# A change to a kernel

A Trainium2 kernel in raw Bass. Each change is traced through the code before it is run; then its result is given, and at the end why.

## The inputs

From the reference program:

~~~python
D_MODEL = 1024
BATCH = 1
SEQ = 1024
DEPTH = 1
DEC_BATCH = 1
DEC_SEQ = 64
PAST_LEN = 128
CHUNK = 64
D_CONV = D_MODEL
CONV_W = 31
D_GMLP = D_MODEL
GMLP_CHUNK = 128
GMLP_GROUPS = 8
GMLP_GW = D_GMLP // GMLP_GROUPS
N_HEADS = 8
HEAD_DIM = 128
N_KV = 2
GQA_G = N_HEADS // N_KV
IDX_HEADS = 8
IDX_DIM = 64
TOPK_MAX = 256
Q_BLOCK = 128
D_FF = 4 * D_MODEL
N_BRANCH = 3
EPS = 1e-6
IN_SPLIT = (2 * D_CONV, 2 * D_GMLP, N_HEADS * HEAD_DIM, N_KV * HEAD_DIM, N_KV * HEAD_DIM,
            IDX_HEADS * IDX_DIM, IDX_DIM, IDX_HEADS, N_BRANCH * D_MODEL)
IN_COLS = 2 * D_CONV + 2 * D_GMLP + N_HEADS * HEAD_DIM + 2 * N_KV * HEAD_DIM + IDX_HEADS * IDX_DIM + IDX_DIM + IDX_HEADS + N_BRANCH * D_MODEL
kernel_name = 'hybrid_stream_conv_gmlp_dsa_step'
_drawn_inputs = setup_inputs
def setup_inputs(seed: int = 0) -> dict:
    key = jax.random.key(seed)
    ks = iter(jax.random.split(key, 40))
    nrm = lambda shape, scale: scale * jax.random.normal(next(ks), shape, jnp.float32)
    D = D_MODEL
    return {
        'x_prompt': nrm((BATCH, SEQ, D), 1.0),
        'x_sample': nrm((DEC_BATCH, DEC_SEQ, D), 1.0),
        'c_prompt': nrm((BATCH, D), 1.0),
        'c_sample': nrm((DEC_BATCH, D), 1.0),
        'cache_k': nrm((DEPTH, DEC_BATCH, PAST_LEN, N_KV, HEAD_DIM), 1.0),
        'cache_v': nrm((DEPTH, DEC_BATCH, PAST_LEN, N_KV, HEAD_DIM), 1.0),
        'cache_kidx': nrm((DEPTH, DEC_BATCH, PAST_LEN, IDX_DIM), 1.0),
        'cache_conv': nrm((DEPTH, DEC_BATCH, CONV_W - 1, D_CONV), 0.5),
        'w_ada': nrm((DEPTH, D, 6 * D), 0.5 * D ** -0.5),
        'b_ada': nrm((DEPTH, 6 * D), 0.1),
        'g_norm1': 1.0 + nrm((DEPTH, D), 0.05),
        'w_in': nrm((DEPTH, D, IN_COLS), D ** -0.5),
        'w_dw': nrm((DEPTH, CONV_W, D_CONV), CONV_W ** -0.5),
        'b_dw': nrm((DEPTH, D_CONV), 0.02),
        'ln_c_g': 1.0 + nrm((DEPTH, D_CONV), 0.05),
        'ln_c_b': nrm((DEPTH, D_CONV), 0.02),
        'w_pa': nrm((DEPTH, D_CONV, D), D_CONV ** -0.5),
        'ln_v_g': 1.0 + nrm((DEPTH, D_GMLP), 0.05),
        'ln_v_b': nrm((DEPTH, D_GMLP), 0.02),
        'w_s': nrm((DEPTH, GMLP_GROUPS, GMLP_CHUNK, GMLP_CHUNK), GMLP_CHUNK ** -0.5),
        'b_s': 1.0 + nrm((DEPTH, GMLP_GROUPS, GMLP_CHUNK), 0.1),
        'w_pb': nrm((DEPTH, D_GMLP, D), D_GMLP ** -0.5),
        'g_q': 1.0 + nrm((DEPTH, HEAD_DIM), 0.05),
        'g_k': 1.0 + nrm((DEPTH, HEAD_DIM), 0.05),
        'w_pc': nrm((DEPTH, N_HEADS * HEAD_DIM, D), (N_HEADS * HEAD_DIM) ** -0.5),
        'w_o': nrm((DEPTH, D, D), D ** -0.5),
        'g_norm2': 1.0 + nrm((DEPTH, D), 0.05),
        'w_1': nrm((DEPTH, D, D_FF), D ** -0.5),
        'b_1': nrm((DEPTH, D_FF), 0.02),
        'w_2': nrm((DEPTH, D_FF, D), D_FF ** -0.5),
        'b_2': nrm((DEPTH, D), 0.02),
    }
def setup_inputs(seed=0):
    import zlib
    import numpy as np
    out = dict(_drawn_inputs(seed))
    spreads = {}
    factors = {'cache_k': 3.787,
     'cache_v': 2.789,
     'b_dw': 8.0,
     'ln_c_g': 8.0,
     'ln_c_b': 32.914,
     'ln_v_b': 2.909,
     'b_s': 4.396,
     'g_q': 8.0,
     'b_1': 6.128,
     'b_2': 47.329,
     'g_norm2': 3.456}
    for name, (base, spread) in spreads.items():
        noise = np.random.default_rng([zlib.crc32(name.encode()), seed]).standard_normal(out[name].shape)
        drawn = base * np.exp(spread * noise) if base else spread * noise
        out[name] = __import__('jax').numpy.asarray(drawn.astype(out[name].dtype))
    for name, factor in factors.items():
        out[name] = (out[name] * factor).astype(out[name].dtype)
    return out
~~~

## The kernel

This version passes the check below. Parts that the changes do not touch are left out, as marked.

~~~python
from contextlib import ExitStack
import concourse.bass as bass
from concourse import mybir
ALU = mybir.AluOpType
ACT = mybir.ActivationFunctionType
AX_X = mybir.AxisListType.X
F32 = mybir.dt.float32
F32R = mybir.dt.float32r
I32 = mybir.dt.int32
P = 128
D = 1024
KT = D // P
SEQ, DEC, PAST = 1024, 64, 128
TT = SEQ // P
CH = 3
CW = 364
NT = CH * CW
TOK = SEQ + DEC
CONV_W = 31
HIST = CONV_W - 1
APW = HIST + SEQ + HIST + DEC
CONV_N = APW - HIST
H, DH, NKV, G = 8, 128, 2, 4
IH, IDIM = 8, 64
CHUNK = 64
TOPK, TOPK_S = 256, 48
NKEY = SEQ + PAST + DEC
EPS = 1e-6
BIG = 1.0e30
LOW = -3.0e38
# ... lines 31 to 33 left out
C_VAL, C_GATE, C_U, C_V = 0, D, 2 * D, 3 * D
# ... lines 35 to 37 left out
C_QI = C_VV + NKV * DH
C_KI = C_QI + IH * IDIM
KIW = IDIM + IH
# ... lines 41 to 53 stand in the diff
N_MLP = N_WO + KT
GT = FG + KT
R_GN1, R_BDW, R_LCG, R_LCB, R_LVG, R_LVB, R_GN2, R_B2 = (KT * i for i in range(8))
R_B1 = 8 * KT
R_GQ = R_B1 + FF // P
R_GK = R_GQ + 1
# ... lines 60 to 65 stand in the diff
for _t in STILES:
    SOFF[_t] = sum(WIDTH[u] for u in STILES if u < _t)
SW = sum(WIDTH[t] for t in STILES)
NS = len(STILES)
BITS = 31
def kcol(t):
    return SEQ if t == TT else 0
def rows(t):
    return DEC if t == TT else P
def wait(eng, sem, value):
    if isinstance(value, int) and value <= 0:
        return
    eng.wait_ge(sem, value)
class Order:
    def __init__(self, eng, sem):
        self.eng, self.sem, self.n = eng, sem, 0
    def mark(self, ins):
        self.n += 1
        ins.then_inc(self.sem, 1)
    def settle(self):
        self.eng.wait_ge(self.sem, self.n)
def hybrid_stream_step(nc, x_prompt, x_sample, c_prompt, c_sample, cache_k, cache_v, cache_kidx, cache_conv,
# ... lines 88 to 91 left out
    with ExitStack() as ctx:
        def sem(name):
            return ctx.enter_context(nc.semaphore(name))
        base = 16640
        at = [base]
        def put(name, shape, dt=F32, offset=None):
            size = 4
            for s in shape[1:]:
                size *= s
            if offset is None:
                offset = at[0]
                at[0] += (size + 31) // 32 * 32
            return nc.alloc_sbuf_tensor_at(name, shape, dt, offset=offset)
        o_xa = at[0]
# ... lines 106 to 112 stand in the diff
        score = put("score", [P, SW])
        o_ap = at[0]
        apad = put("apad", [P, KT, APW])
        xT = put("xT", [P, KT, NT], offset=o_ap)
        qiT = put("qiT", [P, IH * IDIM // P, NT], offset=o_ap)
        kiT = put("kiT", [P, NKEY], offset=o_ap + 4 * (IH * IDIM // P) * NT)
        zT = put("zT", [P, KT, NT], offset=o_ap)
        probs1 = put("probs1", [P, G, SEQ], offset=o_ap)
        kT = put("kT", [P, NKV, NKEY])
        vtok = put("vtok", [P, TT + 2, NKV * DH])
        at[0] = max(at[0], o_b + 8 * KT * NT)
        raw = put("raw", [P, 2, KT, P])
        whi = put("whi", [P, 2, KT, P], F32R)
        wlo = put("wlo", [P, 2, KT, P], F32R)
        st = put("st", [P, 5, (TT + 1) * P])
# ... lines 128 to 133 stand in the diff
        o_q1 = at[0]
# ... lines 135 to 140 stand in the diff
        mod = put("mod", [P, 2, MODS])
        gain1 = put("gain1", [P, 2, KT])
        gain2 = put("gain2", [P, 2, KT])
        b2g = put("b2g", [P, 2, KT])
# ... lines 145 to 148 left out
        gq = put("gq", [P, 1])
        one = put("one", [P, 1])
        ones_row = put("ones_row", [1, P])
        bs_row = put("bs_row", [1, KT, P], offset=o_q1)
# ... lines 153 to 161 left out
        ri = put("ri", [P, H])
        assert at[0] <= nc.sbuf_usable_end, at[0]
        acc = ctx.enter_context(nc.psum_tensor("acc", [P, 2, CH, 512], F32))
# ... lines 165 to 170 stand in the diff
        m_d = nc.dram_tensor("m_d", [KT, P, NT], F32).ap()
        w_load = [sem("w_load0"), sem("w_load1")]
        w_hi, w_split = sem("w_hi"), sem("w_split")
        prod = sem("prod")
        ev_act = sem("ev_act")
        ev_dve = sem("ev_dve")
        o_dve, o_pool = sem("o_dve"), sem("o_pool")
        par_ld, par_tr, par_ok = sem("par_ld"), sem("par_tr"), sem("par_ok")
        ones_ok, iota_ok, dist_ok = sem("ones_ok"), sem("iota_ok"), sem("dist_ok")
# ... lines 180 to 186 stand in the diff
        kc_ld, kc_tr, kc_ev = sem("kc_ld"), sem("kc_tr"), sem("kc_ev")
        cv_ld = sem("cv_ld")
        ws_ld, ws_tr, ws_eva, ws_evd, ws_ok = (sem(n) for n in ("ws_ld", "ws_tr", "ws_eva", "ws_evd", "ws_ok"))
        bs_ld = sem("bs_ld")
        sc_mm, sc_relu, sc_add = sem("sc_mm"), sem("sc_relu"), sem("sc_add")
        mask_ok = sem("mask_ok")
        srch = sem("srch")
        glu_done = sem("glu_done")
        hist_ld, hist_tr, hist_ok = sem("hist_ld"), sem("hist_tr"), sem("hist_ok")
        conv_ch, conv_ok = sem("conv_ch"), sem("conv_ok")
        gate_st = [sem("gate_st0"), sem("gate_st1")]
        qk_mm, qk_rt, qk_ri, qk_ok = sem("qk_mm"), sem("qk_rt"), sem("qk_ri"), sem("qk_ok")
        kv_tr, kv_ev, k_out, q_st, out_dma = sem("kv_tr"), sem("kv_ev"), sem("k_out"), sem("q_st"), sem("out_dma")
# ... lines 200 to 204 left out
        vg_ch, vg_ok, vg_tr, vg_ev = sem("vg_ch"), sem("vg_ok"), sem("vg_tr"), sem("vg_ev")
# ... lines 206 to 217 left out
        win = w_in[0].rearrange("(k p) c -> p k c", p=P)
        v_pa, v_pb, v_pc, v_o, v_1 = (w[0].rearrange("(k p) c -> p k c", p=P) for w in (w_pa, w_pb, w_pc, w_o, w_1))
        v_2 = w_2[0].rearrange("(g k p) c -> g p k c", p=P, k=FG)
        v_ada = w_ada[0].rearrange("(k p) c -> p k c", p=P)
        x_rows = [x_prompt[0, t * P:(t + 1) * P, :] for t in range(TT)] + [x_sample[0]]
        def stage(i, n=NT, p=P):
            return st[0:p, i, 0:n]
        def chunks(ap):
            return ap.rearrange("p (c n) -> p c n", c=CH)
        def product(s, m=P):
            return acc[0:m, s, :, 0:CW]
# ... lines 229 to 232 left out
        def flat(ap, n):
            return ap.rearrange("p (c n) -> p c n", n=n)
# ... lines 235 to 241 left out
        SCORES = [(t, c, min(512, WIDTH[t] - c), h) for t in STILES for c in range(0, WIDTH[t], 512)
                  for h in range(IH)]
        NSC = len(SCORES)
# ... lines 245 to 261 left out
        def _(sp):
# ... lines 263 to 270 left out
            sp.dma_start(st[0:CONV_W, 3, 0:D], w_dw[0]).then_inc(par_ld, 16)
            def load_x(t):
                if t >= 3:
                    sp.wait_ge(x_tr, 2 * (t - 3) + 2)
# ... lines 275 to 288 stand in the diff
            load_w(N_KI, win[:, :, C_KI:C_KI + KIW], 0, KIW)
            load_w(N_QI, win[:, :, C_QI:C_QI + P], N_QI % 2)
            sp.wait_ge(x_eva, TT + 1)
            sp.wait_ge(x_evd, TT + 1)
            sp.wait_ge(ones_ok, 6)
            sp.dma_start(xT_d, xT[:, :, :]).then_inc(xs_d, 16)
# ... lines 295 to 312 stand in the diff
            load_run(N_WO, v_o, KT)
            with sp.Fori(0, NG) as g:
# ... lines 315 to 327 left out
        def _(pool):
            own = Order(pool, o_pool)
            own.mark(nc.gpsimd.memset(ident[:, :], 0.0))
            nc.gpsimd.memset(mean_d[:, :], 1.0 / D).then_inc(ones_ok, 1)
            nc.gpsimd.memset(mean_h[:, :], 1.0 / DH).then_inc(ones_ok, 1)
            nc.gpsimd.memset(ones_row[:, :], 1.0).then_inc(ones_ok, 1)
# ... lines 334 to 341 stand in the diff
            def split_tile(n, count, s, m=P, k=KT):
                pool.wait_ge(w_load[s], 16 * count)
                wait(pool, prod, n - 1)
                part = raw[:, s, 0:k, 0:m]
                nc.gpsimd.tensor_tensor(whi[:, s, 0:k, 0:m], part, one[:, 0:1].unsqueeze(2).broadcast_to([P, k, m]),
                                        ALU.mult).then_inc(w_hi, 1)
                pool.wait_ge(w_hi, n + 1)
                nc.gpsimd.tensor_tensor(wlo[:, s, 0:k, 0:m], part, whi[:, s, 0:k, 0:m].bitcast(F32),
                                        ALU.subtract).then_inc(w_split, 1)
            def split_pair(n0, i, j):
                split_tile(2 * i + (n0 + j), i + ((n0 + j) // 2 + 1), (n0 + j) % 2)
# ... lines 353 to 359 left out
            lo_parts(xa, 0)
            split_tile(2, 2, 0)
            pool.wait_ge(ws_eva, 1)
# ... lines 363 to 370 stand in the diff
                for j in range(2):
                    split_pair(N_GLU + 2, i, j)
                pool.wait_ge(ev_act, 2 * i + (N_GLU + 2))
                nc.gpsimd.tensor_tensor(apad[:, bass.ds(i, 1), HIST:HIST + SEQ], st[:, 2:3, 0:SEQ],
# ... lines 375 to 383 stand in the diff
                part = probs(a, h)
                nc.gpsimd.tensor_scalar(part, part, ri[0:part.shape[0], i % H:i % H + 1], None, ALU.mult).then_inc(pr_ok, 1)
            for b, (n0, x) in enumerate(((N_PC + 2, xb), (N_PB + 2, xa))):
# ... lines 387 to 418 left out
        @block.scalar
        def _(act):
# ... lines 421 to 428 stand in the diff
                nc.scalar.activation(xT[:, 0:4, P * t:P * t + r],
                                     aux[:, 0, 0:4 * r].rearrange("p (k n) -> p k n", k=4), ACT.Copy).then_inc(x_eva, 1)
# ... lines 431 to 444 left out
            act.dma_start(st[:, 3, 0:D].rearrange("p (g j) -> p g j", g=KT),
                          w_s[0].rearrange("g i j -> i g j")).then_inc(ws_ld, 16)
# ... lines 447 to 453 stand in the diff
            nc.scalar.activation(wmT[:, 4:8, :], flat(aux[:, 1, :], P), ACT.Copy).then_inc(ws_eva, 1)
            act.wait_ge(xs_d, 16)
            for j in range(IH * IDIM // P):
                act.wait_ge(prod, N_QI + j + 1)
                nc.scalar.activation(chunks(qiT[:, j, :]), product((N_QI + j) % 2), ACT.Copy).then_inc(ev_act, 1)
            act.wait_ge(kw_ev, 4)
# ... lines 460 to 493 stand in the diff
                nc.scalar.activation(chunks(stage(0)), product(s), ACT.Copy)
                nc.scalar.activation(chunks(stage(1)), product(s), ACT.Square).then_inc(ev_act, 1)
                for c in range(CH):
                    act.wait_ge(qk_mm, CH * idx + (c + 1))
# ... lines 498 to 505 left out
            for j in range(NKV):
                n = N_KV + NKV + j
                act.wait_ge(prod, n + 1)
                act.wait_ge(qk_ok, NKV)
# ... lines 510 to 517 stand in the diff
                for j in range(2):
                    qk_tile(2 * i + (N_Q + j), (N_Q + j) % 2, 2 * i + (NKV + j))
                    act.wait_ge(qk_ok, 2 * i + (NKV + j + 1))
# ... lines 521 to 526 stand in the diff
                    wait(act, ln_mm, first + max(k - 1, 0))
                    nc.scalar.activation(stage(k % 2), src[:, k, 0:NT], ACT.Square).then_inc(ln_sq, 1)
# ... lines 529 to 531 left out
                nc.scalar.activation(chunks(stage(2)), product(0), ACT.Copy).then_inc(ln_mean, 1)
                act.wait_ge(ln_var, nth + 1)
                nc.scalar.activation(stage(4), stage(3), ACT.Sqrt, bias=eps[:, 0:1]).then_inc(ln_rt, 1)
# ... lines 535 to 540 stand in the diff
                    nc.scalar.activation(stage(j), stage(j), ACT.Silu, bias=par[:, bass.ds(2 * i + (R_LCB + j), 1)],
                                         scale=par[:, bass.ds(2 * i + (R_LCG + j), 1)]).then_inc(lnc_s, 1)
                    act.wait_ge(lnc_s, 2 * i + (j + 1))
                    act.dma_start(ya_d[bass.ds(2 * i + j, 1)].rearrange("a p n -> p (a n)"), stage(j)).then_inc(ya_st[j], 16)
# ... lines 545 to 547 left out
            act.dma_start(new_conv_p[0, 0], st[0:HIST, 4, 0:D]).then_inc(tl_st, 16)
            act.dma_start(new_conv_s[0, 0], st[0:HIST, 3, 0:D]).then_inc(tl_st, 16)
            with act.Fori(0, KT // 2) as i:
                for j in range(2):
# ... lines 552 to 570 stand in the diff
                            act.wait_ge(yb_ok, 2 * i + (j + 1))
                        nc.scalar.activation(st[:, 4, a:b], aux[:, (m + 1) % 2, 0:b - a], ACT.Copy).then_inc(mix_ev, 1)
# ... lines 573 to 672 left out
        def _(dve):
# ... lines 674 to 685 left out
            own.mark(nc.vector.tensor_scalar(gq[:, :], par[:, R_GQ:R_GQ + 1], float(DH) ** -0.5, None, ALU.mult))
            for t in range(TT + 1):
                dve.wait_ge(x_tr, 2 * t + 2)
# ... lines 689 to 704 stand in the diff
                for k in range(KT):
                    wait(dve, h_ok, KT * nth + k if k else 0)
                    step(nc.vector.tensor_tensor(stage(0), src[:, k, :], stage(3), ALU.mult))
                    wait(dve, h_lo, KT * nth + k - 1 if k > 1 else 0)
                    out = 1 + 3 * (k % 2)
                    for g, (a, b) in enumerate(((0, SEQ), (SEQ, NT))):
                        ins = nc.vector.tensor_scalar(st[:, out, a:b], st[:, 0, a:b], gain[:, g, k:k + 1],
# ... lines 712 to 731 left out
            nc.vector.tensor_copy(wmT[:, 0:4, :], flat(aux[:, 0, :], P)).then_inc(ws_evd, 1)
            dve.wait_ge(kc_tr, 1)
            nc.vector.tensor_copy(kT[:, :, SEQ:SEQ + PAST], flat(aux[:, 0, 0:2 * P], P)).then_inc(kc_ev, 1)
            dve.wait_ge(kw_ev, 4)
# ... lines 736 to 741 stand in the diff
                out = score_of(t)[:, c:c + w]
                part = st[0:rows(t), i % 2, 0:w]
                if h == 0:
                    nc.vector.tensor_scalar(out, part, wi[0:rows(t), t, h:h + 1], None, ALU.mult).then_inc(sc_add, 1)
# ... lines 746 to 758 left out
            PER_BIT = NS + 4
# ... lines 760 to 783 left out
            with dve.Fori(0, KT) as i:
# ... lines 785 to 799 left out
                for w in range(2, CONV_W):
                    link(nc.vector.scalar_tensor_tensor(conv, row[:, w:w + CONV_N], tap[:, w:w + 1], conv,
                                                        ALU.mult, ALU.add))
                link(nc.vector.scalar_tensor_tensor(conv, row[:, 0:CONV_N], tap[:, 0:1], conv, ALU.mult, ALU.add))
                nc.vector.tensor_scalar(row[:, 0:SEQ], conv[:, 0:SEQ], 1.0, None, ALU.mult)
# ... lines 805 to 839 stand in the diff
                step(nc.vector.scalar_tensor_tensor(chunks(stage(3)), product(1), 1.0, chunks(stage(3)),
                                                    ALU.mult, ALU.subtract))
# ... lines 842 to 888 left out
            def mix_pair(i):
                for j in range(2):
# ... lines 891 to 896 left out
                    nc.vector.tensor_scalar(stage(0), stage(0), par[:, bass.ds(2 * i + (R_LVG + j), 1)],
                                            par[:, bass.ds(2 * i + (R_LVB + j), 1)], ALU.mult, ALU.add).then_inc(vg_ok, 1)
                    wait(dve, gv_st, 16 * (2 * i + j))
                    wait(dve, mix_mm, 6 * i + 3 * j)
                    for m, (a, w, r) in enumerate(((0, 512, P), (512, 512, P), (SEQ, P, P))):
# ... lines 902 to 907 stand in the diff
                mix_pair(i)
            dve.wait_ge(gv_st, 16 * KT)
# ... lines 910 to 1001 left out
        def _(pe):
# ... lines 1003 to 1012 left out
            for t in range(TT + 1):
                r = rows(t)
                pe.wait_ge(x_ld[t % 3], 16 * (t // 3 + 1))
                for half, done in ((0, x_eva), (1, x_evd)):
                    wait(pe, done, t)
                    for k in range(4):
                        last = nc.tensor.transpose(aux[:, half, r * k:r * (k + 1)],
# ... lines 1020 to 1022 left out
            def square_sums(first):
                for k in range(KT):
                    pe.wait_ge(sq_ok, first + k + 1)
                    for c in range(CH):
                        last = nc.tensor.matmul(acc[:, 1, c, 0:CW], mean_d[:, :], st[:, k % 2, CW * c:CW * (c + 1)],
                                                start=(k == 0), stop=(k == KT - 1))
# ... lines 1029 to 1043 stand in the diff
                    for k in range(nk):
                        for p, (w, half) in enumerate(((whi, 0), (whi, 1), (wlo, 0))):
                            last = nc.tensor.matmul(acc[0:m, s, c, 0:CW], w[:, s, k, 0:m],
# ... lines 1047 to 1052 stand in the diff
                        wait(pe, evacuated, 2 * i + (base + j - 1))
                        gemm(2 * i + (n0 + j), (n0 + j) % 2, x)
                if base == 0:
                    pair(0)
                with pe.Fori(int(base == 0), count // 2) as i:
                    pair(i)
# ... lines 1059 to 1074 left out
            for half in range(2):
                for g in range(4):
                    last = nc.tensor.transpose(aux[:, half, P * g:P * (g + 1)],
# ... lines 1078 to 1080 left out
            for n in range(NKV):
                last = nc.tensor.transpose(aux[:, 0, P * n:P * (n + 1)], st[:, 4, P * (n + 1):P * (n + 2)], ident[:, :])
            last.then_inc(kc_tr, 1)
# ... lines 1084 to 1106 stand in the diff
                    if c < 2:
                        wait(pe, qk_rt, CH * idx)
                    else:
                        pe.wait_ge(qk_rt, CH * idx + 1)
# ... lines 1111 to 1114 left out
            def to_tokens(src, first, done):
                for m, (tiles, bank) in enumerate(((range(0, 4), 0), (range(4, 8), 1), ((TT,), 0))):
                    if m == 2:
                        pe.wait_ge(done, first + 1)
                    for q, t in enumerate(tiles):
# ... lines 1120 to 1126 stand in the diff
                if j:
                    pe.wait_ge(kv_ev, CH * j)
# ... lines 1129 to 1141 left out
            pe.wait_ge(kv_ev, CH * 2 * NKV)
            with pe.Fori(0, H // 2) as i:
                for j in range(2):
# ... lines 1145 to 1150 stand in the diff
                        nc.tensor.matmul(acc[:, 0, c, 0:CW], mean_d[:, :], src[:, k, CW * c:CW * (c + 1)],
                                         start=(k == 0), stop=(k == KT - 1))
                    pe.wait_ge(ln_sq, KT * nth + k + 1)
                    for c in range(CH):
                        last = nc.tensor.matmul(acc[:, 1, c, 0:CW], mean_d[:, :], st[:, k % 2, CW * c:CW * (c + 1)],
                                                start=(k == 0), stop=(k == KT - 1))
                    last.then_inc(ln_mm, 1)
# ... lines 1158 to 1164 stand in the diff
                for k in range(4):
                    last = nc.tensor.transpose(aux[0:HIST, m % 2, P * k:P * (k + 1)], ctail[:, 4 * (m % 2) + k, m // 2, :],
                                               ident[:, :])
                last.then_inc(tail_tr, 1)
# ... lines 1169 to 1175 stand in the diff
            pe.wait_ge(bs_ld, 16)
# ... lines 1177 to 1184 stand in the diff
                        last.then_inc(vg_tr, 1)
                    g = bass.ds(2 * i + j, 1)
# ... lines 1187 to 1295 left out
~~~

## The check

Each version is built for the chip and then run in the instruction-level simulator with its race detector on. The run must end, and the outputs must be finite and agree with the reference within bounds. A version can fail by a data race, a semaphore race, a deadlock, NaN or inf, wrong values, a read of memory that it has not written, or a refusal by the build. The simulator fills memory that was never written with NaN and refuses most reads of bytes that still belong to an earlier tile.

## Change 1, to the kernel above

~~~diff
--- before.py
+++ after.py
@@ -41,13 +41,13 @@
 C_GL = C_KI + KIW
 N_KI = 0
 N_QI = 1
-N_GLU = N_QI + IH * IDIM // P
+N_KV = N_QI + IH * IDIM // P
+N_Q = N_KV + 2 * NKV
+N_GLU = N_Q + H
 N_GATE = N_GLU + 2 * KT
-N_KV = N_GATE + 3 * KT
-N_Q = N_KV + 2 * NKV
-N_VG = N_Q + H
-N_U = N_VG + KT
-N_PC = N_U + KT
+N_U = N_GATE + 3 * KT
+N_VG = N_U + KT
+N_PC = N_VG + KT
 N_PB = N_PC + KT
 N_PA = N_PB + KT
 N_WO = N_PA + KT
@@ -60,6 +60,8 @@
 R_N = R_GK + 1
 M_SH1, M_SC1, M_G1, M_SH2, M_SC2, M_G2 = (KT * i for i in range(6))
 MODS = 6 * KT
+MOD1 = 2 * KT
+ADA1 = MOD1 // 2
 STILES = list(range(2, TT)) + [TT]
 WIDTH = [(t + 1) * P for t in range(TT)] + [PAST + DEC]
 SOFF = {}
@@ -106,7 +108,7 @@
         xa = put("xa", [P, 2, KT, NT], F32R)
         x1T = put("x1T", [P, KT, NT], offset=o_xa)
         xf = put("xf", [P, 2, FG, NT], F32R, offset=o_xa + 4 * KT * NT)
-        wada = put("wada", [P, 4, KT, 2 * P], offset=o_xa)
+        wada = put("wada", [P, ADA1, KT, 2 * P], offset=o_xa)
         o_b = at[0]
         xb = put("xb", [P, 2, KT, NT], F32R)
         at[0] = o_b
@@ -128,6 +130,7 @@
         ident = put("ident", [P, P])
         mean_d = put("mean_d", [P, P])
         mean_h = put("mean_h", [P, P])
+        o_dist = at[0]
         dist = put("dist", [P, SEQ])
         dist01 = put("dist01", [P, 3 * P])
         wmT = put("wmT", [P, KT, P])
@@ -135,6 +138,7 @@
         qt = put("qt", [P, H, P])
         qt2 = put("qt2", [P, H, P], offset=o_q1 - 4 * KT * P)
         kiwi = put("kiwi", [P, TT + 1, KIW], offset=o_q1)
+        wmod = [put(f"wmod{j}", [P, KT, P], offset=o) for j, o in enumerate((o_dist, o_q1))]
         par = put("par", [P, R_N])
         mod_b = put("mod_b", [P, MODS + 2 * KT])
         cT = put("cT", [P, 2, KT])
@@ -165,6 +169,7 @@
         aux = ctx.enter_context(nc.psum_tensor("aux", [P, 2, 512], F32))
         xT_d = nc.dram_tensor("xT_d", [P, KT, NT], F32).ap()
         gate_d = nc.dram_tensor("gate_d", [3 * KT, P, NT], F32).ap()
+        u_d = nc.dram_tensor("u_d", [KT, P, NT], F32).ap()
         q_d = nc.dram_tensor("q_d", [H, P, NT], F32).ap()
         ya_d = nc.dram_tensor("ya_d", [KT, P, NT], F32).ap()
         yb_d = nc.dram_tensor("yb_d", [KT, P, NT], F32).ap()
@@ -180,7 +185,9 @@
         x_ld = [sem(f"x_ld{i}") for i in range(3)]
         x_tr, x_eva, x_evd, xs_d = sem("x_tr"), sem("x_eva"), sem("x_evd"), sem("xs_d")
         silu_ok, ada_mm, mod_ok = sem("silu_ok"), sem("ada_mm"), sem("mod_ok")
-        ada_ld = [sem(f"ada_ld{i}") for i in range(4)]
+        ada_ld = [sem(f"ada_ld{s}") for s in range(ADA1)]
+        wmod_ld = [sem("wmod_ld0"), sem("wmod_ld1")]
+        u_ld = sem("u_ld")
         sq_ok, sq_mm, rt_ok = sem("sq_ok"), sem("sq_mm"), sem("rt_ok")
         h_ok, h_hi, h_lo = sem("h_ok"), sem("h_hi"), sem("h_lo")
         kw_tr, kw_ev, ki_ok = sem("kw_tr"), sem("kw_ev"), sem("ki_ok")
@@ -275,14 +282,10 @@
                 sp.dma_start(stage(t % 3, D, rows(t)), x_rows[t]).then_inc(x_ld[t % 3], 16)
             for t in range(3):
                 load_x(t)
-            for s in range(4):
+            for s in range(ADA1):
                 sp.dma_start(wada[:, s], v_ada[:, :, 2 * P * s:2 * P * (s + 1)]).then_inc(ada_ld[s], 16)
-            for t in range(3, TT + 1):
-                load_x(t)
-            with sp.Fori(1, MODS // 8) as i:
-                for s in range(4):
-                    sp.wait_ge(ada_mm, 4 * i + (s - 3))
-                    sp.dma_start(wada[:, s], v_ada[:, :, bass.ds((4 * i + s) * 2 * P, 2 * P)]).then_inc(ada_ld[s], 16)
+                if s < TT - 2:
+                    load_x(s + 3)
             def load_w(n, src, s, m=P, k=KT):
                 wait(sp, w_split, n - 1)
                 sp.dma_start(raw[:, s, 0:k, 0:m], src).then_inc(w_load[s], 16)
@@ -295,18 +298,34 @@
             sp.dma_start(vtok[:, TT, :], cache_v[0, 0].rearrange("j n d -> j (n d)")).then_inc(cv_ld, 16)
             for j in range(1, 4):
                 load_w(N_QI + j, win[:, :, C_QI + P * j:C_QI + P * (j + 1)], (N_QI + j) % 2)
-            with sp.Fori(0, KT) as i:
-                for j, col in enumerate((C_VAL, C_GATE)):
-                    load_w(N_GLU + 2 * i + j, win[:, :, bass.ds(P * i + col, P)], (N_GLU + j) % 2)
             def load_run(n0, view, count, col=0):
                 with sp.Fori(0, count // 2) as i:
                     for j in range(2):
                         load_w(n0 + 2 * i + j, view[:, :, bass.ds(2 * P * i + (col + P * j), P)], (n0 + j) % 2)
-            load_run(N_GATE, win, 3 * KT, C_GL)
+            def load_wmod(i, j):
+                if not isinstance(i, int) or i:
+                    sp.wait_ge(ada_mm, 2 * i + (ADA1 + j - 1))
+                sp.dma_start(wmod[j][:, :, :], v_ada[:, :, bass.ds(2 * P * i + (MOD1 + j) * P, P)]).then_inc(wmod_ld[j], 16)
+            def gate_pair(i):
+                for j in range(2):
+                    load_w(N_GATE + 2 * i + j, win[:, :, bass.ds(2 * P * i + (C_GL + P * j), P)], (N_GATE + j) % 2)
+                for j in range(2):
+                    load_wmod(i, j)
             load_run(N_KV, win, 2 * NKV, C_K)
             load_run(N_Q, win, H, C_Q)
+            with sp.Fori(0, KT) as i:
+                for j, col in enumerate((C_VAL, C_GATE)):
+                    load_w(N_GLU + 2 * i + j, win[:, :, bass.ds(P * i + col, P)], (N_GLU + j) % 2)
+            sp.wait_ge(out_dma, 32)
+            gate_pair(0)
+            with sp.Fori(1, 3 * KT // 2) as i:
+                gate_pair(i)
+            with sp.Fori(0, KT // 2) as i:
+                for j in range(2):
+                    load_w(N_U + 2 * i + j, win[:, :, bass.ds(2 * P * i + (C_U + P * j), P)], (N_U + j) % 2)
+                for j in range(2):
+                    load_wmod(i + 3 * KT // 2, j)
             load_run(N_VG, win, KT, C_V)
-            load_run(N_U, win, KT, C_U)
             load_run(N_PC, v_pc, KT)
             load_run(N_PB, v_pb, KT)
             load_run(N_PA, v_pa, KT)
@@ -334,8 +353,6 @@
             nc.gpsimd.memset(eps[:, :], EPS).then_inc(ones_ok, 1)
             nc.gpsimd.memset(one[:, :], 1.0)
             nc.gpsimd.memset(xT[:, :, TOK:NT], 0.0).then_inc(ones_ok, 1)
-            nc.gpsimd.iota(dist[:, :], pattern=[[-1, SEQ]], base=SEQ - P, channel_multiplier=1,
-                           allow_small_or_imprecise_dtypes=True).then_inc(iota_ok, 1)
             own.settle()
             nc.gpsimd.affine_select(out=ident[:, :], in_=ident[:, :], compare_op=ALU.not_equal, fill=1.0,
                                     base=0, pattern=[[-1, P]], channel_multiplier=1).then_inc(ones_ok, 1)
@@ -363,8 +380,9 @@
             pool.wait_ge(ws_evd, 1)
             nc.gpsimd.affine_select(out=wmT[:, :, :], in_=wmT[:, :, :], compare_op=ALU.is_ge, fill=0.0,
                                     base=0, pattern=[[0, KT], [1, P]], channel_multiplier=-1).then_inc(ws_ok, 1)
-            for n in range(3, N_GLU + 2):
-                split_tile(n, n // 2 + 1, n % 2)
+            with pool.Fori(0, (N_GLU - 1) // 2) as i:
+                for j in range(2):
+                    split_pair(3, i, j)
             pool.wait_ge(sc_mm, NSC)
             nc.gpsimd.memset(apad[:, :, 0:HIST], 0.0).then_inc(glu_done, 1)
             with pool.Fori(0, KT) as i:
@@ -375,9 +393,15 @@
                                         st[:, 3:4, 0:SEQ], ALU.mult)
                 nc.gpsimd.tensor_tensor(apad[:, bass.ds(i, 1), APW - DEC:APW], st[:, 2:3, SEQ:TOK],
                                         st[:, 3:4, SEQ:TOK], ALU.mult).then_inc(glu_done, 1)
-            with pool.Fori(0, (N_PC - N_GATE) // 2) as i:
+            with pool.Fori(0, (N_VG - N_GATE) // 2) as i:
                 for j in range(2):
                     split_pair(N_GATE + 2, i, j)
+            pool.wait_ge(ada_mm, ADA1 + MODS - MOD1)
+            nc.gpsimd.iota(dist[:, :], pattern=[[-1, SEQ]], base=SEQ - P, channel_multiplier=1,
+                           allow_small_or_imprecise_dtypes=True).then_inc(iota_ok, 1)
+            with pool.Fori(0, KT // 2) as i:
+                for j in range(2):
+                    split_pair(N_VG + 2, i, j)
             for i in range(len(ATT) * G):
                 a, h = divmod(i, G)
                 pool.wait_ge(rs_ok, i + 1)
@@ -421,8 +445,6 @@
             act.wait_ge(par_ok, 3)
             nc.scalar.activation(cT[:, :, :], mod_b[:, MODS:MODS + 2 * KT].rearrange("p (g k) -> p g k", g=2),
                                  ACT.Silu).then_inc(silu_ok, 1)
-            act.wait_ge(iota_ok, 1)
-            nc.scalar.activation(dist[:, :], dist[:, :], ACT.Abs).then_inc(dist_ok, 1)
             for t in range(TT + 1):
                 act.wait_ge(x_tr, 2 * t + 1)
                 r = rows(t)
@@ -447,7 +469,6 @@
             act.dma_start(st[:, 4, 0:IDIM], cache_kidx[0, 0]).then_inc(kc_ld, 16)
             act.dma_start(st[:, 4, IDIM:2 * IDIM], cache_kidx[0, 0]).then_inc(kc_ld, 16)
             act.dma_start(st[:, 4, P:3 * P], cache_k[0, 0].rearrange("j n d -> j (n d)")).then_inc(kc_ld, 16)
-            act.dma_start(st[0:HIST, 2, 0:D], cache_conv[0, 0]).then_inc(hist_ld, 16)
             act.wait_ge(prod, N_KI + 1)
             nc.scalar.activation(chunks(stage(0, NT, KIW)), product(0, KIW), ACT.Copy).then_inc(ev_act, 1)
             act.wait_ge(ws_tr, 2)
@@ -460,34 +481,6 @@
             act.dma_start(new_ki_p[0, 0].rearrange("(t p) c -> p t c", p=P), kiwi[:, 0:TT, 0:IDIM]).then_inc(out_dma, 16)
             act.dma_start(new_ki_s[0, 0], kiwi[0:DEC, TT, 0:IDIM]).then_inc(out_dma, 16)
             act.wait_ge(kw_tr, 3)
-            act.wait_ge(ki_ok, 1)
-            for i, (t, c, w, h) in enumerate(SCORES):
-                act.wait_ge(sc_mm, i + 1)
-                wait(act, sc_add, i - 1)
-                nc.scalar.activation(st[0:rows(t), i % 2, 0:w], aux[0:rows(t), i % 2, 0:w], ACT.Relu).then_inc(sc_relu, 1)
-            act.wait_ge(hist_tr, 1)
-            act.wait_ge(ws_tr, 2)
-            with act.Fori(0, KT) as i:
-                act.wait_ge(prod, 2 * i + (N_GLU + 1))
-                act.wait_ge(glu_done, i + 1)
-                nc.scalar.activation(chunks(stage(2)), product(N_GLU % 2), ACT.Copy).then_inc(ev_act, 1)
-                act.wait_ge(prod, 2 * i + (N_GLU + 2))
-                nc.scalar.activation(chunks(stage(3)), product((N_GLU + 1) % 2), ACT.Sigmoid).then_inc(ev_act, 1)
-            act.wait_ge(sc_add, NSC)
-            def gate_pair(i):
-                for j in range(2):
-                    act.wait_ge(prod, 2 * i + (N_GATE + 1 + j))
-                    wait(act, gate_st[j], 16 * i)
-                    nc.scalar.activation(chunks(stage(j)), product((N_GATE + j) % 2), ACT.Sigmoid).then_inc(ev_act, 1)
-                    act.wait_ge(ev_act, 2 * i + (N_GATE + 1 + j))
-                    act.dma_start(gate_d[bass.ds(2 * i + j, 1)].rearrange("a p n -> p (a n)"),
-                                  stage(j)).then_inc(gate_st[j], 16)
-            gate_pair(0)
-            with act.Fori(1, 3 * KT // 2) as i:
-                gate_pair(i)
-            for j in range(2):
-                act.wait_ge(gate_st[j], 16 * 3 * KT // 2)
-            act.wait_ge(glu_done, KT + 1)
             def qk_tile(n, s, idx):
                 act.wait_ge(prod, n + 1)
                 wait(act, qk_ok, idx)
@@ -510,8 +503,6 @@
                 wait(act, kv_tr, CH * (NKV + j) if j else 0)
                 nc.scalar.activation(chunks(stage(0)), product(n % 2), ACT.Copy).then_inc(ev_act, 1)
             act.wait_ge(kv_ev, CH * 2 * NKV)
-            act.wait_ge(out_dma, 32)
-            act.dma_start(bs_row[:, :, :], b_s[0:1]).then_inc(bs_ld, 16)
             act.dma_start(new_v_p[0, 0].rearrange("(t p) n d -> p t (n d)", p=P), vtok[:, 0:TT, :]).then_inc(out_dma, 16)
             act.dma_start(new_v_s[0, 0].rearrange("j n d -> j (n d)"), vtok[0:DEC, TT + 1, :]).then_inc(out_dma, 16)
             def query_pair(i):
@@ -521,6 +512,43 @@
                     act.dma_start(q_d[bass.ds(2 * i + j, 1)].rearrange("a p n -> p (a n)"), stage(4)).then_inc(q_st, 16)
             with act.Fori(0, H // 2) as i:
                 query_pair(i)
+            act.wait_ge(qk_ok, NKV + H)
+            act.dma_start(st[0:HIST, 2, 0:D], cache_conv[0, 0]).then_inc(hist_ld, 16)
+            for i, (t, c, w, h) in enumerate(SCORES):
+                act.wait_ge(sc_mm, i + 1)
+                wait(act, sc_add, i - 1)
+                nc.scalar.activation(st[0:rows(t), i % 2, 0:w], aux[0:rows(t), i % 2, 0:w], ACT.Relu).then_inc(sc_relu, 1)
+            act.wait_ge(hist_tr, 1)
+            act.wait_ge(ws_tr, 2)
+            with act.Fori(0, KT) as i:
+                act.wait_ge(prod, 2 * i + (N_GLU + 1))
+                act.wait_ge(glu_done, i + 1)
+                nc.scalar.activation(chunks(stage(2)), product(N_GLU % 2), ACT.Copy).then_inc(ev_act, 1)
+                act.wait_ge(prod, 2 * i + (N_GLU + 2))
+                nc.scalar.activation(chunks(stage(3)), product((N_GLU + 1) % 2), ACT.Sigmoid).then_inc(ev_act, 1)
+            act.wait_ge(sc_add, NSC)
+            def gate_pair(i):
+                for j in range(2):
+                    act.wait_ge(prod, 2 * i + (N_GATE + 1 + j))
+                    wait(act, gate_st[j], 16 * i)
+                    nc.scalar.activation(chunks(stage(j)), product((N_GATE + j) % 2), ACT.Sigmoid).then_inc(ev_act, 1)
+                    act.wait_ge(ev_act, 2 * i + (N_GATE + 1 + j))
+                    act.dma_start(gate_d[bass.ds(2 * i + j, 1)].rearrange("a p n -> p (a n)"),
+                                  stage(j)).then_inc(gate_st[j], 16)
+            gate_pair(0)
+            with act.Fori(1, 3 * KT // 2) as i:
+                gate_pair(i)
+            with act.Fori(0, KT // 2) as i:
+                for j in range(2):
+                    act.wait_ge(prod, 2 * i + (N_U + 1 + j))
+                    act.wait_ge(gate_st[j], 16 * i + 16 * 3 * KT // 2)
+                    nc.scalar.activation(chunks(stage(j)), product((N_U + j) % 2), ACT.Gelu_apprx_tanh).then_inc(ev_act, 1)
+                    act.wait_ge(ev_act, 2 * i + (N_U + 1 + j))
+                    act.dma_start(u_d[bass.ds(2 * i + j, 1)].rearrange("a p n -> p (a n)"), stage(j)).then_inc(gate_st[j], 16)
+            for j in range(2):
+                act.wait_ge(gate_st[j], 16 * 4 * KT // 2)
+            act.wait_ge(ada_mm, ADA1 + MODS - MOD1)
+            act.dma_start(bs_row[:, :, :], b_s[0:1]).then_inc(bs_ld, 16)
             def layer_norm_stats(src, nth):
                 first = KT * nth
                 for k in range(KT):
@@ -535,6 +563,8 @@
             act.wait_ge(conv_ok, KT)
             act.wait_ge(qk_ok, NKV + H)
             layer_norm_stats(apad, 0)
+            act.wait_ge(iota_ok, 1)
+            nc.scalar.activation(dist[:, :], dist[:, :], ACT.Abs).then_inc(dist_ok, 1)
             def swish_pair(i):
                 for j in range(2):
                     act.wait_ge(lnc_n, 2 * i + (j + 1))
@@ -552,19 +582,18 @@
                     act.wait_ge(prod, 2 * i + (N_VG + j + 1))
                     nc.scalar.activation(zT[:, bass.ds(2 * i + j, 1), :].rearrange("p a (c n) -> p (a c) n", c=CH),
                                          product((N_VG + j) % 2), ACT.Gelu_apprx_tanh).then_inc(ev_act, 1)
-            act.wait_ge(ev_act, N_U)
+            act.wait_ge(ev_act, N_PC)
             act.wait_ge(ya_st[0], 16 * KT // 2)
             act.wait_ge(ya_st[1], 16 * KT // 2)
             layer_norm_stats(zT, 1)
             with act.Fori(0, KT // 2) as i:
                 for j in range(2):
+                    act.wait_ge(vg_ok, 2 * i + (j + 1))
+                    act.dma_start(zT[:, bass.ds(2 * i + j, 1), :].rearrange("p a n -> p (a n)"),
+                                  u_d[bass.ds(2 * i + j, 1)].rearrange("a p n -> p (a n)")).then_inc(u_ld, 16)
                     act.wait_ge(vg_ev, 6 * i + (3 * j + 3))
                     act.dma_start(new_gv_s[0, 0, :, bass.ds(2 * P * i + P * j, P)],
                                   st[0:DEC, 1, SEQ:SEQ + P]).then_inc(gv_st, 16)
-                    act.wait_ge(prod, 2 * i + (N_U + j + 1))
-                    act.wait_ge(vg_ok, 2 * i + (j + 1))
-                    nc.scalar.activation(zT[:, bass.ds(2 * i + j, 1), :].rearrange("p a (c n) -> p (a c) n", c=CH),
-                                         product((N_U + j) % 2), ACT.Gelu_apprx_tanh).then_inc(ev_act, 1)
                     for m, (a, b) in enumerate(((0, 512), (512, SEQ), (SEQ, TOK))):
                         act.wait_ge(mix_mm, 6 * i + (3 * j + m + 1))
                         if m == 0:
@@ -689,16 +718,15 @@
                 r = rows(t)
                 nc.vector.tensor_copy(xT[:, 4:8, P * t:P * t + r],
                                       aux[:, 1, 0:4 * r].rearrange("p (k n) -> p k n", k=4)).then_inc(x_evd, 1)
-            dve.wait_ge(ada_mm, MODS // 2)
-            for g in range(2):
-                nc.vector.tensor_tensor(mod[:, g, :], flat(acc[:, 0, 0, 0:2 * MODS], 2)[:, :, g], mod_b[:, 0:MODS],
-                                        ALU.add).then_inc(mod_ok, 1)
-            dve.wait_ge(mod_ok, 2)
-            for g in range(2):
-                for gain, m, r in ((gain1, M_SC1, R_GN1), (gain2, M_SC2, R_GN2)):
+            def modulation(psum, a, b, done, gain, m, r):
+                for g in range(2):
+                    nc.vector.tensor_tensor(mod[:, g, a:b], flat(psum, 2)[:, :, g], mod_b[:, a:b], ALU.add).then_inc(mod_ok, 1)
+                dve.wait_ge(mod_ok, done)
+                for g in range(2):
                     own.mark(nc.vector.scalar_tensor_tensor(gain[:, g, :], mod[:, g, m:m + KT], 1.0, par[:, r:r + KT],
                                                             ALU.add, ALU.mult))
-                own.mark(nc.vector.tensor_tensor(b2g[:, g, :], mod[:, g, M_G2:M_G2 + KT], par[:, R_B2:R_B2 + KT], ALU.mult))
+            dve.wait_ge(ada_mm, ADA1)
+            modulation(acc[:, 0, 0, 0:2 * MOD1], 0, MOD1, 2, gain1, M_SC1, R_GN1)
             def normalise(src, nth, gain, shift, add_b2):
                 dve.wait_ge(rt_ok, nth + 1)
                 step(nc.vector.reciprocal(stage(3), stage(2)))
@@ -736,6 +764,36 @@
             scale = float(IDIM) ** -0.5 * float(IH) ** -0.5
             nc.vector.tensor_scalar(wi[:, 0:TT, :], kiwi[:, 0:TT, IDIM:KIW], scale, None, ALU.mult)
             nc.vector.tensor_scalar(wi[0:DEC, TT, :], kiwi[0:DEC, TT, IDIM:KIW], scale, None, ALU.mult).then_inc(ki_ok, 1)
+            dve.wait_ge(ws_tr, 2)
+            def norm_qk(idx, out_pieces, gain):
+                dve.wait_ge(qk_rt, CH * idx + CH)
+                nc.vector.reciprocal(stage(3), stage(2)).then_inc(qk_ri, 1)
+                dve.wait_ge(qk_ri, idx + 1)
+                for out, a, b in out_pieces:
+                    ins = nc.vector.scalar_tensor_tensor(out, st[:, 0, a:b], gain, st[:, 3, a:b], ALU.mult, ALU.mult)
+                ins.then_inc(qk_ok, 1)
+            for j in range(NKV):
+                norm_qk(j, [(kT[:, j, 0:SEQ], 0, SEQ), (kT[:, j, SEQ + PAST:NKEY], SEQ, TOK)], par[:, R_GK:R_GK + 1])
+                if j:
+                    dve.wait_ge(k_out, 16 * 2 * j)
+                for m, (a, w, r) in enumerate(((0, 512, P), (512, 512, P), (SEQ, P, DEC))):
+                    dve.wait_ge(kv_tr, CH * j + m + 1)
+                    nc.vector.tensor_copy(st[0:r, 4, a:a + w], aux[0:r, m % 2, 0:w]).then_inc(kv_ev, 1)
+            dve.wait_ge(cv_ld, 16)
+            for j in range(NKV):
+                for m, (a, b, r) in enumerate(((0, 4, P), (4, 8, P), (TT + 1, TT + 2, DEC))):
+                    dve.wait_ge(kv_tr, CH * (NKV + j) + m + 1)
+                    nc.vector.tensor_copy(vtok[0:r, a:b, DH * j:DH * (j + 1)],
+                                          flat(aux[0:r, m % 2, 0:P * (b - a)], P)).then_inc(kv_ev, 1)
+            dve.wait_ge(k_out, 16 * 2 * NKV)
+            def query_pair(i):
+                for j in range(2):
+                    wait(dve, q_st, 16 * (2 * i + j))
+                    norm_qk(2 * i + (NKV + j), [(stage(4), 0, NT)], gq[:, 0:1])
+            query_pair(0)
+            with dve.Fori(1, H // 2) as i:
+                query_pair(i)
+            dve.wait_ge(q_st, 16 * H)
             dve.wait_ge(ki_ok, 1)
             for i, (t, c, w, h) in enumerate(SCORES):
                 dve.wait_ge(sc_relu, i + 1)
@@ -805,35 +863,10 @@
                 nc.vector.tensor_scalar(row[:, TOK:NT], conv[:, 0:NT - TOK], 0.0, None, ALU.mult)
                 nc.vector.tensor_copy(row[:, SEQ:TOK], conv[:, CONV_N - DEC:CONV_N]).then_inc(conv_ok, 1)
                 dve.wait_ge(conv_ok, i + 1)
-            def norm_qk(idx, out_pieces, gain):
-                dve.wait_ge(qk_rt, CH * idx + CH)
-                nc.vector.reciprocal(stage(3), stage(2)).then_inc(qk_ri, 1)
-                dve.wait_ge(qk_ri, idx + 1)
-                for out, a, b in out_pieces:
-                    ins = nc.vector.scalar_tensor_tensor(out, st[:, 0, a:b], gain, st[:, 3, a:b], ALU.mult, ALU.mult)
-                ins.then_inc(qk_ok, 1)
-            for j in range(NKV):
-                norm_qk(j, [(kT[:, j, 0:SEQ], 0, SEQ), (kT[:, j, SEQ + PAST:NKEY], SEQ, TOK)], par[:, R_GK:R_GK + 1])
-                if j:
-                    dve.wait_ge(k_out, 16 * 2 * j)
-                for m, (a, w, r) in enumerate(((0, 512, P), (512, 512, P), (SEQ, P, DEC))):
-                    dve.wait_ge(kv_tr, CH * j + m + 1)
-                    nc.vector.tensor_copy(st[0:r, 4, a:a + w], aux[0:r, m % 2, 0:w]).then_inc(kv_ev, 1)
-            dve.wait_ge(cv_ld, 16)
-            for j in range(NKV):
-                for m, (a, b, r) in enumerate(((0, 4, P), (4, 8, P), (TT + 1, TT + 2, DEC))):
-                    dve.wait_ge(kv_tr, CH * (NKV + j) + m + 1)
-                    nc.vector.tensor_copy(vtok[0:r, a:b, DH * j:DH * (j + 1)],
-                                          flat(aux[0:r, m % 2, 0:P * (b - a)], P)).then_inc(kv_ev, 1)
-            dve.wait_ge(k_out, 16 * 2 * NKV)
-            def query_pair(i):
-                for j in range(2):
-                    wait(dve, q_st, 16 * (2 * i + j))
-                    norm_qk(2 * i + (NKV + j), [(stage(4), 0, NT)], gq[:, 0:1])
-            query_pair(0)
-            with dve.Fori(1, H // 2) as i:
-                query_pair(i)
-            dve.wait_ge(q_st, 16 * H)
+            dve.wait_ge(ada_mm, ADA1 + MODS - MOD1)
+            modulation(aux[:, 0, 0:2 * (MODS - MOD1)], MOD1, MODS, 4, gain2, M_SC2, R_GN2)
+            for g in range(2):
+                own.mark(nc.vector.tensor_tensor(b2g[:, g, :], mod[:, g, M_G2:M_G2 + KT], par[:, R_B2:R_B2 + KT], ALU.mult))
             def layer_norm_stats(nth):
                 dve.wait_ge(ln_mean, nth + 1)
                 step(nc.vector.tensor_tensor(stage(3), stage(2), stage(2), ALU.mult))
@@ -902,6 +935,7 @@
                         dve.wait_ge(vg_tr, 6 * i + (3 * j + m + 1))
                         nc.vector.tensor_copy(st[0:r, 1, a:a + w], aux[0:r, m % 2, 0:w]).then_inc(vg_ev, 1)
                     dve.wait_ge(mix_ev, 6 * i + (3 * j + 3))
+                    dve.wait_ge(u_ld, 16 * (2 * i + (j + 1)))
                     nc.vector.tensor_tensor(row, row, stage(4), ALU.mult).then_inc(yb_ok, 1)
             mix_pair(0)
             with dve.Fori(1, KT // 2) as i:
@@ -1029,15 +1063,14 @@
                     last.then_inc(sq_mm, 1)
             square_sums(0)
             pe.wait_ge(silu_ok, 1)
-            with pe.Fori(0, MODS // 8) as i:
-                for s in range(4):
-                    pe.wait_ge(ada_ld[s], 16 * i + 16)
-                    for m in range(2):
-                        for k in range(KT):
-                            last = nc.tensor.matmul(acc[:, 0, 0, bass.ds(16 * i + (4 * s + 2 * m), 2)],
-                                                    wada[:, s, k, P * m:P * (m + 1)], cT[:, :, k],
-                                                    start=(k == 0), stop=(k == KT - 1))
-                    last.then_inc(ada_mm, 1)
+            for s in range(ADA1):
+                pe.wait_ge(ada_ld[s], 16)
+                for m in range(2):
+                    for k in range(KT):
+                        last = nc.tensor.matmul(acc[:, 0, 0, 4 * s + 2 * m:4 * s + 2 * m + 2],
+                                                wada[:, s, k, P * m:P * (m + 1)], cT[:, :, k],
+                                                start=(k == 0), stop=(k == KT - 1))
+                last.then_inc(ada_mm, 1)
             def gemm(n, s, x, m=P, nk=KT):
                 pe.wait_ge(w_split, n + 1)
                 for c in range(CH):
@@ -1047,6 +1080,12 @@
                                                     x[:, half, k, CW * c:CW * (c + 1)],
                                                     start=(k == 0 and p == 0), stop=(k == nk - 1 and p == 2))
                 last.then_inc(prod, 1)
+            def modulate(i, j):
+                pe.wait_ge(wmod_ld[j], 16 * i + 16)
+                for k in range(KT):
+                    last = nc.tensor.matmul(aux[:, 0, bass.ds(4 * i + 2 * j, 2)], wmod[j][:, k, :], cT[:, :, k],
+                                            start=(k == 0), stop=(k == KT - 1))
+                last.then_inc(ada_mm, 1)
             def gemm_pairs(n0, count, x, evacuated, base):
                 def pair(i):
                     for j in range(2):
@@ -1084,23 +1123,6 @@
             for j in range(1, IH * IDIM // P):
                 pe.wait_ge(ev_act, N_QI + j - 1)
                 gemm(N_QI + j, (N_QI + j) % 2, xa)
-            pe.wait_ge(ev_act, N_GLU)
-            pe.wait_ge(ki_ok, 1)
-            pe.wait_ge(kc_ev, 1)
-            pe.wait_ge(ws_eva, 1)
-            for i, (t, c, w, h) in enumerate(SCORES):
-                wait(pe, sc_relu, i - 1)
-                half = IDIM * (h % 2)
-                nc.tensor.matmul(aux[0:rows(t), i % 2, 0:w], qiT[half:half + IDIM, h // 2, P * t:P * t + rows(t)],
-                                 kiT[half:half + IDIM, kcol(t) + c:kcol(t) + c + w], start=True, stop=True).then_inc(sc_mm, 1)
-            pe.wait_ge(sc_relu, NSC)
-            pe.wait_ge(hist_ld, 16)
-            for k in range(KT):
-                last = nc.tensor.transpose(aux[:, 0, 32 * k:32 * k + HIST], st[0:HIST, 2, P * k:P * (k + 1)],
-                                           ident[0:HIST, 0:HIST])
-            last.then_inc(hist_tr, 1)
-            gemm_pairs(N_GLU, 2 * KT, xa, ev_act, N_GLU)
-            gemm_pairs(N_GATE, 3 * KT, xa, ev_act, N_GATE)
             def head_means(idx):
                 pe.wait_ge(ev_act, idx + (N_KV + 1) if idx_is_k(idx) else idx + (N_KV + 1 + NKV))
                 for c in range(CH):
@@ -1120,7 +1142,8 @@
                         part = src(t)
                         last = nc.tensor.transpose(aux[0:part.shape[1], bank, P * q:P * (q + 1)], part, ident[:, :])
                     yield last
-            pe.wait_ge(hist_ok, 1)
+            pe.wait_ge(kc_ev, 1)
+            pe.wait_ge(ws_eva, 1)
             for j in range(NKV):
                 pe.wait_ge(ev_act, N_KV + j - 1)
                 gemm(N_KV + j, (N_KV + j) % 2, xa)
@@ -1145,6 +1168,27 @@
                     pe.wait_ge(ev_act, 2 * i + (N_Q + j - 1))
                     gemm(2 * i + (N_Q + j), (N_Q + j) % 2, xa)
                     head_means(2 * i + (NKV + j))
+            pe.wait_ge(ev_act, N_GLU)
+            pe.wait_ge(ki_ok, 1)
+            pe.wait_ge(qk_rt, CH * (NKV + H))
+            for i, (t, c, w, h) in enumerate(SCORES):
+                wait(pe, sc_relu, i - 1)
+                half = IDIM * (h % 2)
+                nc.tensor.matmul(aux[0:rows(t), i % 2, 0:w], qiT[half:half + IDIM, h // 2, P * t:P * t + rows(t)],
+                                 kiT[half:half + IDIM, kcol(t) + c:kcol(t) + c + w], start=True, stop=True).then_inc(sc_mm, 1)
+            pe.wait_ge(sc_relu, NSC)
+            pe.wait_ge(hist_ld, 16)
+            for k in range(KT):
+                last = nc.tensor.transpose(aux[:, 0, 32 * k:32 * k + HIST], st[0:HIST, 2, P * k:P * (k + 1)],
+                                           ident[0:HIST, 0:HIST])
+            last.then_inc(hist_tr, 1)
+            gemm_pairs(N_GLU, 2 * KT, xa, ev_act, N_GLU)
+            pe.wait_ge(hist_ok, 1)
+            with pe.Fori(0, (N_VG - N_GATE) // 2) as i:
+                for j in range(2):
+                    pe.wait_ge(ev_act, 2 * i + (N_GATE + j - 1))
+                    gemm(2 * i + (N_GATE + j), (N_GATE + j) % 2, xa)
+                    modulate(i, j)
             def layer_norm_sums(src, nth):
                 for k in range(KT):
                     for c in range(CH):
@@ -1158,7 +1202,7 @@
             pe.wait_ge(conv_ok, KT)
             pe.wait_ge(ev_act, N_VG)
             layer_norm_sums(apad, 0)
-            pe.wait_ge(qk_rt, CH * (NKV + H))
+            pe.wait_ge(mod_ok, 4)
             for m in range(4):
                 if m >= 2:
                     pe.wait_ge(tail_ev, m - 1)
@@ -1169,7 +1213,7 @@
             pe.wait_ge(ln_ok, 1)
             pe.wait_ge(lnc_n, KT)
             gemm_pairs(N_VG, KT, xa, ev_act, N_VG)
-            pe.wait_ge(ev_act, N_U)
+            pe.wait_ge(ev_act, N_PC)
             layer_norm_sums(zT, 1)
             pe.wait_ge(ln_ok, 2)
             pe.wait_ge(tail_ev, 4)
@@ -1177,8 +1221,6 @@
             pe.wait_ge(ws_ok, 1)
             def mix_pair(i):
                 for j in range(2):
-                    pe.wait_ge(ev_act, 2 * i + (N_U + j - 1))
-                    gemm(2 * i + (N_U + j), (N_U + j) % 2, xa)
                     pe.wait_ge(vg_ok, 2 * i + (j + 1))
                     wait(pe, mix_ev, 6 * i + 3 * j)
                     for last in to_tokens(lambda t: st[:, 0, P * t:P * (t + 1)], 6 * i + 3 * j, vg_ev):
~~~

### Trace

1. The diff, in order.
- Constants: tile order becomes KI, QI, KV, Q, GLU, GATE, U, VG. `MOD1`=16, `ADA1`=8.
- SBUF: `wada` gets 8 slots; `wmod[0]` lies at `o_dist`, `wmod[1]` at `o_q1`.
- DRAM and semaphores: `u_d`, `ada_ld[8]`, `wmod_ld`, `u_ld`.
- SP: new load order, `load_wmod`, `sp.wait_ge(out_dma, 32)`.
- Pool: looped splits, `iota` moved late.
- Act: K/Q/V before scores; U evacuated through stages 0/1 to `u_d`; `out_dma` wait dropped; `bs_row` and Abs moved; `u_ld` loads into `zT`.
- DVE: modulation in two parts, `norm_qk` block moved up, wait on `u_ld`.
- PE: 8 ada steps, `modulate` into `aux` bank 0, blocks reordered, `mod_ok` wait.

2. Tile numbers. N_KV=5, N_Q=9, N_GLU=17, N_GATE=33, N_U=57, N_VG=65, N_PC=73. Pool's `with pool.Fori(0, (N_GLU - 1) // 2)` gives 8 pairs, n=3..18. The first pair has n=3, count 0+(3//2+1)=2, slot 1, and n=4, count 3, slot 0. The last has i=7: n=17, count 9, slot 1, and n=18, count 10, slot 0. This equals `n // 2 + 1`. Pairs from N_GATE+2 run 16 times (35..66), then N_VG+2 runs four (67..74). The chain has no gap.

3. Sizes. `wada` takes 8·8·256·4 = 65536 bytes; `xa` takes 2·8·1092·4 = 69888, so `wada` stays inside it. `dist` is 4096 bytes and `wmod[0]` is 8·128·4 = 4096. `qt` is 4096 at `o_q1`, the same as `wmod[1]`. No space is added by the aliases.

4. First modulation part. PE writes acc columns 4s+2m, last 4·7+2=30..31, that is 32 columns = 2·MOD1. DVE waits `ada_mm` 8 and reads 0:32. `mod_ok` reaches 2 for gain1. Complete.

5. Second part. PE trips: i=0..15, columns 4i+2j, last 62..63, equal to 2·(48−16)=64. Source columns are (16+2i+j)·128. The load guard is `2 * i + (ADA1 + j - 1)`: i=1, j=0 gives 9, which is modulate(0,0) done; i=1, j=1 gives 10; i=15, j=1 gives 38, and modulate(14,1) makes 8+29+1=38. Each slot is free when reloaded. SP sends 12 gate pairs and 4 U pairs, 16 in all. Could another matmul clear these columns? Each group starts and stops alone in the bank, and the Trainium skill (PSUM) says that `first_mm` clears bits, not data. DVE reads only after `ada_mm` 40, and PE's tail transposes into aux wait `mod_ok` 4.

6. `wmod[0]` against `dist`: Pool waits `ada_mm` 40 before `iota`, and Act waits `iota_ok` before Abs. No earlier toucher of `dist` is printed. Closed.

7. U path. Does stage(j) get rewritten before its DMA has read it? Act waits `gate_st[j]` at 16i+192; gate makes 12 increments of 16 = 192, so U trip 0 follows the last gate store, and trip 3 waits 240. The final wait is 16·16=256. On the way back, `u_ld` is loaded into `zT` tile k after `vg_ok` k+1, and DVE waits 16·(k+1) before `yb_ok`. DVE produces the next `vg_ok` after that wait in its own stream, so only one `u_ld` DMA is in flight.

8. PE order before K: `pe.wait_ge(kc_ev, 1)` follows DVE's `ws_evd` copy in DVE's stream, and `ws_eva` frees bank 1. Before scores, `ki_ok` and `qk_rt` 30 hold, and Act's `hist_ld` load of stage 2 waits `qk_ok` 10. After scores, Act's GLU writes of stage 2 wait `hist_tr`. These close.

9. `wmod[1]` lies on `kiwi` (9·72·4 = 2592 bytes at `o_q1`). `kiwi` is read by DVE for `wi`, and by two DMAs: `new_ki_p` and `new_ki_s`, each `.then_inc(out_dma, 16)`. DVE's reads finish before the scores, and SP reaches gate loads only after GLU splits that need earlier products. Which line covers the two DMAs? Only `sp.wait_ge(out_dma, 32)`.

10. Who increments `out_dma`? After the KI stores, Act goes on through K and V and issues `new_v_p` and `new_v_s`, also `.then_inc(out_dma, 16)`. The old Act stream held `act.wait_ge(out_dma, 32)` directly before them, so 32 could only mean both KI stores. The diff removes that line with the `bs_row` load. What precedes the V stores now is `act.wait_ge(kv_ev, CH * 2 * NKV)`, a count from DVE copies. No other printed line between them waits on `out_dma`; lines 498 to 505 are left out and are not guessed at.

11. When does SP reach its wait? After `load_run(N_Q...)` and the GLU loads. Tile 48's load waits `w_split` 47, so Pool has split tile 46, after tile 44's product; PE reaches GLU after `qk_rt` 30, long after V. By then Act has issued both V stores. Four DMAs thus feed the semaphore, target 64, with no printed wait on `out_dma` between the first two and the last two. Unless something else orders them, a value of 32 could be `new_v_p` plus `new_v_s`, or a mix of partial engine counts. The Trainium skill's DMA page states that completion is not FIFO per issuing engine, and that a wait on a shared semaphore can pass through a later DMA's early increments. On hardware timing the KI stores are likely long finished.

12. Consequence for memory: `load_wmod(0, 1)` then writes `o_q1` while `new_ki_p` might still read `kiwi`. That data race follows from the wait; the ambiguous wait itself comes first.

13. Remaining: `bs_row` at `o_q1` is loaded after `ada_mm` 40, so `wmod[1]`'s readers are done. It also inherits the KI-store question of step 11.

14. Forecast. The counts, sizes and alias lifetimes hold, but the wait for 32 on `out_dma` is open to the V stores' increments on every schedule. A race detector should report that semaphore race at SP's wait, before the dependent overwrite of `kiwi` (data race, second in rank). Values in the simulator would probably be right.

Verdict before the run: it fails with a semaphore race (chance of passing: 9 in 100).

### Result

The version passed the check.

## Why change 1 passed

A near version failed with a semaphore race:

~~~text
SemaphoreRace: PE (I-5635) waits for semaphore $125 ada_ld >= 112, which can be met by SP (I-142) (incremented it to 112) and also by SP (I-143) (incremented it to 128): on hardware the wait may pass after either.
~~~

From that version to this one:

~~~diff
--- before.py
+++ after.py
@@ -186,5 +186,5 @@
         x_tr, x_eva, x_evd, xs_d = sem("x_tr"), sem("x_eva"), sem("x_evd"), sem("xs_d")
         silu_ok, ada_mm, mod_ok = sem("silu_ok"), sem("ada_mm"), sem("mod_ok")
-        ada_ld = sem("ada_ld")
+        ada_ld = [sem(f"ada_ld{s}") for s in range(ADA1)]
         wmod_ld = [sem("wmod_ld0"), sem("wmod_ld1")]
         u_ld = sem("u_ld")
@@ -284,5 +284,5 @@
                 load_x(t)
             for s in range(ADA1):
-                sp.dma_start(wada[:, s], v_ada[:, :, 2 * P * s:2 * P * (s + 1)]).then_inc(ada_ld, 16)
+                sp.dma_start(wada[:, s], v_ada[:, :, 2 * P * s:2 * P * (s + 1)]).then_inc(ada_ld[s], 16)
                 if s < TT - 2:
                     load_x(s + 3)
@@ -1065,5 +1065,5 @@
             pe.wait_ge(silu_ok, 1)
             for s in range(ADA1):
-                pe.wait_ge(ada_ld, 16 * (s + 1))
+                pe.wait_ge(ada_ld[s], 16)
                 for m in range(2):
                     for k in range(KT):
~~~

The closest risk that the near run demonstrates is the first modulation load. There all eight `wada` loads incremented one `ada_ld`, and PE waited `16 * (s + 1)`. The message names `>= 112`, which is s = 6 (16·7); 128 is s = 7. These two loads are issued with no `load_x` between them, since `if s < TT - 2` ends at s = 5. Either load's 16 increments, or a mix, can supply the last counts, so PE could read `wada[:, 6]` before it has landed. The Trainium skill (DMA page) states the rule: a wait that counts only some of the DMAs in flight on one semaphore can pass before those have landed, because engines finish independently. With `ada_ld[s]` and `pe.wait_ge(ada_ld[s], 16)`, only one DMA can meet each wait.

The place the trace blamed, `sp.wait_ge(out_dma, 32)`, raised no report. Likely other waits order the two `kiwi` stores before the V stores: the shared semaphore's waits for 16 to 96 drew no report either, though no printed wait on `ada_ld` separates those loads. That is an inference about the checker. No single printed line proves this order, but `wmod[1]` over `kiwi` does not rest on it alone: Act issues the `q_d` stores after the `kiwi` stores, on each ring that both use their writes come after the `kiwi` stores' reads, and `dve.wait_ge(q_st, 16 * H)` holds the scores, and with them the gate loads, until they are complete; not run on the chip.

The trace in hindsight. Steps 10 to 14 made the forecast wrong. They found that `act.wait_ge(out_dma, 32)` had gone and that four stores feed the semaphore, which is true, but step 14 turned it into a report "on every schedule". The waits between the `kiwi` stores and the V stores, on `k_out` and `kv_ev`, were visible and should have lowered the certainty. The passing version still has those lines.

Step 4 counted `ada_mm` and the columns but never asked which DMA can meet `pe.wait_ge(ada_ld[s], 16)`, the access that the near version broke.

Step 11 also picked the wrong tile: GLU ends at tile 32, whose load waits `w_split` 31; the split of tile 30 needs `prod` 29, so tile 28, already a GLU tile, is done. The conclusion that V stores were issued by then stands.

To carry over. When a change issues several loads ahead of their consumer, check that every increment a wait does not count is ordered after that wait or after the increments that it counts; when it removes a wait between two groups on one semaphore, trace the waits that remain between them before forecasting a report.
